# A change to a kernel

A Trainium2 kernel in Tile. Each change is traced through the code before it is run; then its result is given, and at the end why.

## The inputs

From the reference program:

~~~python
D_MODEL = 1024
BATCH = 1
SEQ = 512
DEPTH = 1
CONV_DIM = 512
CONV_WIDTH = 31
GLA_HEADS = 4
GLA_DK = 128
GLA_DV = 256
GLA_LOWRANK = 16
GLA_TAU = 16.0
GLA_CHUNK = 64
QK_DIM = GLA_HEADS * GLA_DK
V_DIM = GLA_HEADS * GLA_DV
N_BRANCH = 2
N_GROUPS = 4
EXPERTS_PER_GROUP = 8
N_EXPERTS = N_GROUPS * EXPERTS_PER_GROUP
TOP_K = 2
D_EXPERT = 512
EPS = 1e-6
N_MOD = 6
IN_SIZES = (2 * CONV_DIM, QK_DIM, QK_DIM, V_DIM, V_DIM, GLA_LOWRANK, N_BRANCH * D_MODEL)
IN_DIM = 2 * CONV_DIM + 2 * QK_DIM + 2 * V_DIM + GLA_LOWRANK + N_BRANCH * D_MODEL
kernel_name = "hybrid_conv_gla_hmoe_adaln_block"
_drawn_inputs = setup_inputs
def setup_inputs(seed: int = 0) -> dict:
    key = jax.random.key(seed)
    ks = jax.random.split(key, 32)
    f32 = jnp.float32
    L, D = DEPTH, D_MODEL
    def nrm(k, shape, scale):
        return jax.random.normal(k, shape, f32) * scale
    def gain(k, shape):
        return 1.0 + 0.05 * jax.random.normal(k, shape, f32)
    return {
        "x": jax.random.normal(ks[0], (BATCH, SEQ, D), f32),
        "c": jax.random.normal(ks[1], (BATCH, D), f32),
        "w_ada": nrm(ks[2], (L, D, N_MOD * D), 0.5 * D ** -0.5),
        "b_ada": nrm(ks[3], (L, N_MOD * D), 0.02),
        "g_norm1": gain(ks[4], (L, D)),
        "w_in": nrm(ks[5], (L, D, IN_DIM), D ** -0.5),
        "w_dw": nrm(ks[6], (L, CONV_WIDTH, 1, CONV_DIM), CONV_WIDTH ** -0.5),
        "b_dw": nrm(ks[7], (L, CONV_DIM), 0.02),
        "g_conv_ln": gain(ks[8], (L, CONV_DIM)),
        "b_conv_ln": nrm(ks[9], (L, CONV_DIM), 0.02),
        "w_conv_pw": nrm(ks[10], (L, CONV_DIM, D), CONV_DIM ** -0.5),
        "b_conv_pw": nrm(ks[11], (L, D), 0.02),
        "w_a2": nrm(ks[12], (L, GLA_LOWRANK, QK_DIM), GLA_LOWRANK ** -0.5),
        "b_a2": nrm(ks[13], (L, QK_DIM), 0.02),
        "g_gla_norm": gain(ks[14], (L, V_DIM)),
        "w_gla_o": nrm(ks[15], (L, V_DIM, D), V_DIM ** -0.5),
        "w_out": nrm(ks[16], (L, D, D), D ** -0.5),
        "g_norm2": gain(ks[17], (L, D)),
        "w_router_g": nrm(ks[18], (L, D, N_GROUPS), D ** -0.5),
        "b_router_g": nrm(ks[19], (L, N_GROUPS), 0.01),
        "w_router_e": nrm(ks[20], (L, D, N_EXPERTS), D ** -0.5),
        "b_router_e": nrm(ks[21], (L, N_EXPERTS), 0.01),
        "w1": nrm(ks[22], (L, N_EXPERTS, D, D_EXPERT), D ** -0.5),
        "w3": nrm(ks[23], (L, N_EXPERTS, D, D_EXPERT), D ** -0.5),
        "w2": nrm(ks[24], (L, N_EXPERTS, D_EXPERT, D), D_EXPERT ** -0.5),
        "w_ada_f": nrm(ks[25], (D, 2 * D), 0.5 * D ** -0.5),
        "b_ada_f": nrm(ks[26], (2 * D,), 0.02),
        "g_final": gain(ks[27], (D,)),
    }
def setup_inputs(seed=0):
    import zlib
    import numpy as np
    out = dict(_drawn_inputs(seed))
    spreads = {}
    factors = {'b_ada': 3.148,
     'g_norm1': 4.174,
     'b_dw': 8.0,
     'g_conv_ln': 6.823,
     'b_conv_ln': 23.778,
     'b_conv_pw': 23.677,
     'b_a2': 8.0,
     'g_gla_norm': 7.477,
     'g_norm2': 3.353,
     'b_router_g': 8.0,
     'b_router_e': 31.064}
    for name, (base, spread) in spreads.items():
        noise = np.random.default_rng([zlib.crc32(name.encode()), seed]).standard_normal(out[name].shape)
        drawn = base * np.exp(spread * noise) if base else spread * noise
        out[name] = __import__('jax').numpy.asarray(drawn.astype(out[name].dtype))
    for name, factor in factors.items():
        out[name] = (out[name] * factor).astype(out[name].dtype)
    return out
~~~

## The kernel

This version passes the check below. Parts that the changes do not touch are left out, as marked.

~~~python
from contextlib import ExitStack
import concourse.bass as bass
import concourse.tile as tile
from concourse import mybir
from concourse._compat import with_exitstack
from concourse.masks import make_identity
F32 = mybir.dt.float32
F32R = mybir.dt.float32r
BF16 = mybir.dt.bfloat16
I32 = mybir.dt.int32
U32 = mybir.dt.uint32
AF = mybir.ActivationFunctionType
ALU = mybir.AluOpType
PSUM = bass.MemoryType.PSUM
P = 128
S = 512
D = 1024
ND = D // P
NT = S // P
CONV = 512
NC = CONV // P
WID = 31
H = 4
DK = 128
DV = 256
RANK = 16
TAU = 16.0
NG = 4
EPG = 8
NE = NG * EPG
NR = NG + NE
NP = NE // 2
DE = 512
CAP = 64
EMPTY = 1024
EPS = 1e-6
QSCALE = DK ** -0.5
BIG = 3.0e38
OFF_Q = 2 * CONV
OFF_K = OFF_Q + H * DK
OFF_V = OFF_K + H * DK
OFF_R = OFF_V + H * DV
OFF_A1 = OFF_R + H * DV
OFF_G = OFF_A1 + RANK
CW = 256
LO_EVERY = 2
BEHIND = 150
WARM = 30, 5, 5
AHEAD = 1
NEXT = 3
DIRECT = {0: 0}
NW = 14
TAIL = [[(c, c + 256) for c in range(0, 1024, 256)], [(0, 256), (256, 512), (512, 640), (640, 768), (768, 896), (896, 1024)]]
@with_exitstack
def kernel_body(ctx: ExitStack, tc: tile.TileContext, a, dbg=None):
    nc = tc.nc
    V, A, G, T, SY = nc.vector, nc.scalar, nc.gpsimd, nc.tensor, nc.sync
    def tt(out, in0, in1, op):
        return V.tensor_tensor(out, in0, in1, op=op)
    def stt(out, in0, scalar, in1, op0, op1):
        return V.scalar_tensor_tensor(out, in0, scalar, in1, op0=op0, op1=op1)
    def split(src, hi, lo):
        A.copy(hi, src)
        tt(lo, src, hi.bitcast(F32), ALU.subtract)
    NOSYNC = mybir.DependencyInfo(mybir.DependencyClass.NoSync, mybir.DependencyReason.DATA)
    raw_ins = lambda ins: getattr(ins, "ins", ins)
    def after(ins, other):
        tc.add_manual_dep(raw_ins(ins), raw_ins(other).name, NOSYNC, reason="order")
    cp = ctx.enter_context(tc.tile_pool(name="cp", bufs=1))
    ps = ctx.enter_context(tc.tile_pool(name="ps", bufs=1, space=PSUM))
    ctx.enter_context(tc.manual_schedule(engines={mybir.EngineType.SP}))
    plo_stack, pa_stack = ExitStack(), ExitStack()
    plo = plo_stack.enter_context(tc.tile_pool(name="plo", bufs=1))
    pa = pa_stack.enter_context(tc.tile_pool(name="pa", bufs=1))
    LOW = {"raw": (4, D), "raw8": (2, 2 * D), "hi": (2, D), "lo": (3, D), "zy": (9, 512), "yc": (8, 512), "v": (4, D), "qk": (8, 512), "tmp": (4, 512), "acc": (2, D)}
    HIGH = {"sr": (4, D), "b": (4, 512), "dd": (2, 512), "mm": (2, 512), "attn": (2, 512),
            "eb": (1, 512), "kd": (1, 512), "kt": (1, 512)}
    def tl(tag, name, shape=None, dt=F32):
        n, w = LOW.get(tag) or HIGH[tag]
        return (plo if tag in LOW else pa).tile([P, w] if shape is None else list(shape), dt, tag=tag, bufs=n, name=name)
    for tag in 'acc yc raw8 zy v qk hi lo raw tmp'.split():
        tl(tag, "place_" + tag)
    def bank(tag, name):
        n = {"mm": 3, "bg": 1, "tr": 2, "g": 2}[tag]
        return ps.tile([P, 512], F32, tag=tag, bufs=n, name=name)
    rows0 = pa.tile([8, P], F32, tag="rows", bufs=4, name="rows0")
    rows1 = pa.tile([24, P], F32, tag="rows", bufs=4, name="rows1")
# ... lines 88 to 90 left out
    def load_x(t):
        xin[t] = tl("v", f"x{t}")
        SY.dma_start(xin[t], a["x"][0, t * P:(t + 1) * P, :])
    def load_ada(j):
        if j % 2 == 0 or j == ND - 1:
            whole = tl("raw8", f"adaw{j}", (P, ND, 2, P))
            adaw[j, 0], adaw[j, 1] = whole[:, 0:4], whole[:, 4:8]
        else:
            adaw[j, 0], adaw[j, 1] = (tl("raw", f"adaw{j}_{h}", (P, 4, 2, P)) for h in range(2))
        for h in range(2):
            for g in range(2):
                SY.dma_start(adaw[j, h][:, :, g, :], w_ada[:, 4 * h:4 * h + 4, g * D + j * P:g * D + (j + 1) * P])
    def load_w(j):
        wst[j] = tl("zy", f"wst{j}", (P, 2, CW))
        SY.dma_start(wst[j], w_in[:, j, 0:2 * CONV].rearrange("p (g f) -> p g f", g=2)[:, :, 0:CW])
    SY.dma_start(rows0, a["c"].rearrange("b (k p) -> (b k) p", p=P))
# ... lines 107 to 112 left out
    wa1 = pa.tile([P, ND, RANK], F32, name="wa1")
# ... lines 114 to 120 left out
    rows2 = pa.tile([WID * NC, P], F32, tag="rows", bufs=4, name="rows2")
    rows3 = pa.tile([28, P], F32, tag="rows", bufs=4, name="rows3")
    rows5 = pa.tile([24, P], F32, tag="rows", bufs=4, name="rows5")
    rows4 = pa.tile([24, P], F32, tag="rows", bufs=4, name="rows4")
    cols6 = plo.tile([P, 3, ND], F32, name="cols6")
# ... lines 126 to 138 left out
    ident = cp.tile([P, P], F32, name="ident")
    make_identity(nc, ident)
    fold = cp.tile([P, NR], F32, name="fold")
    tt(fold, ident[:, 0:NR], ident[:, 64:64 + NR], ALU.add)
    epsc = cp.tile([P, 1], F32, name="epsc")
    V.memset(epsc, EPS)
    tri = pa.tile([P, P], F32, name="tri")
    G.memset(tri, 1.0 / TAU)
    G.affine_select(tri, tri, [[1, P]], ALU.is_ge, 0.0, base=0, channel_multiplier=-1)
    onesc = plo.tile([P, P], F32, name="onesc")
    V.memset(onesc, 1.0 / CONV)
    onesr = plo.tile([P, P], F32R, name="onesr")
    A.activation(onesr, onesc, AF.Copy, scale=float(CONV))
    ones = onesr.bitcast(F32)
    upto = cp.tile([P, P], BF16, name="upto")
    G.memset(upto, 1.0)
    G.affine_select(upto, upto, [[1, P]], ALU.is_ge, 0.0, base=0, channel_multiplier=-1)
    onesb = cp.tile([P, P], BF16, name="onesb")
# ... lines 157 to 161 left out
    slotno = cp.tile([P, P], F32, name="slotno")
# ... lines 163 to 169 left out
    grp = cp.tile([P, NE], U32, name="grp")
    for q in range(NG):
        V.memset(grp[:, q * EPG:(q + 1) * EPG], q + NG)
    lvs = cp.tile([P, 8], F32, name="lvs")
# ... lines 174 to 176 left out
    for l in range(7):
        masks[l] = pa.tile([P, P], U32, name=f"mask{l}")
# ... lines 179 to 182 left out
    A.copy(wa1h, zeros)
    pt = bank("tr", "pt_c0")
    turn_c = T.transpose(pt[:, 0:ND], rows0, ident[0:ND, 0:ND])
    cact = cp.tile([P, ND], F32, name="cact")
    silu = A.activation(cact, pt[:, 0:ND], AF.Silu)
    pw = bank("bg", "warm")
    def warm(n, behind):
        for _ in range(n):
            after(T.matmul(pw, onesb, onesb.unsqueeze(1).to_broadcast([P, 4, P]), start=True, stop=True), behind)
    warm(WARM[0], turn_c)
    ssrx = pa.tile([P, 2, NT], F32, name="ssrx")
# ... lines 194 to 198 left out
        after(A.activation(junk, xin[t], AF.Square, accum_out=ssx[:, t:t + 1]), tab)
    A.activation(rx, ssx, AF.Sqrt, bias=epsc, scale=1.0 / D)
    V.reciprocal(rx, rx)
    def scale_x(c):
        for t in range(NT):
            xs = xin[t][:, c * 512:(c + 1) * 512]
            if c or t < NT - 1:
                ins = A.activation(xs, xs, AF.Copy, scale=rx[:, t:t + 1])
                if c:
                    after(ins, ufs[1 + t // 2])
            else:
                G.tensor_scalar(xs, xs, rx[:, t:t + 1], None, op0=ALU.mult)
    scale_x(0)
    chain = [None]
    uhi = cp.tile([P, ND, S], F32R, tag="U", bufs=2, name="uhi")
    ulo = cp.tile([P, ND, S], F32R, tag="U", bufs=2, name="ulo")
    pa1 = bank("g", "pa1")
    def passes(mm, o, ahi, alo, bhi, blo, first, last):
        mm(o, ahi, bhi, start=first, stop=False)
        mm(o, ahi, blo, start=False, stop=False)
        mm(o, alo, bhi, start=False, stop=last)
    sums, ufs, px = [], [], {}
    cols1 = pa.tile([P, 24], F32, name="cols1")
    g1b = pa.tile([P, ND], F32, name="g1b")
    def first_columns():
        pt = bank("tr", "pt_c1")
        T.transpose(pt[:, 0:24], rows1, ident[0:24, 0:24])
        after(V.tensor_copy(cols1, pt[:, 0:24]), sums[0][2])
        stt(g1b, cols1[:, 8:16], 1.0, cols1[:, 16:24], ALU.add, ALU.mult)
    direct = lambda j: range(ND - DIRECT.get(j, 0), ND)
    def sum_rows(j):
        ac, ac2 = (tl("zy", f"ac{j}_{i}", (P, 2 * P)) for i in range(2))
        for k in range(ND - len(direct(j))):
            w = adaw[j, k // 4][:, k % 4].rearrange("p g f -> p (g f)")
            o = (ac, ac2)[k % 2]
            if k < 2:
                ins = V.tensor_scalar(o, w, cact[:, k:k + 1], None, op0=ALU.mult)
                if sums:
                    after(ins, sums[-1][1])
            else:
                stt(o, w, cact[:, k:k + 1], o, ALU.mult, ALU.add)
        ins = tt(ac, ac, ac2, ALU.add)
        sums.append([ac, ins, ins])
    def turn(j):
        px[j] = bank("tr", f"px{j}")
        for t in range(NT):
            turned_x = T.transpose(px[j][:, t * P:(t + 1) * P], xin[t][:, j * P:(j + 1) * P], ident)
        return turned_x
    def modulation(j):
        ac = sums[j][0]
        pc = bank("g", f"pc{j}")
        for g in range(2):
            for k in direct(j):
                T.matmul(pc[:, g:g + 1], adaw[j, k // 4][:, k % 4, g], cact[:, k:k + 1], start=(g == 0 and k == direct(j)[0]), stop=False)
        for g in range(2):
            summed = T.matmul(pc[:, g:g + 1], ac[:, g * P:(g + 1) * P], ones[:, 0:1], start=(g == 0 and not direct(j)), stop=(g == 1))
        ab = pa.tile([P, 2], F32, tag="ab", bufs=2, name=f"ab{j}")
        if j == 0:
            tt(ab[:, 0:1], pc[:, 0:1], cols1[:, j:j + 1], ALU.add)
            sums[0][1] = stt(ab[:, 1:2], pc[:, 1:2], cols1[:, 16 + j:17 + j], g1b[:, j:j + 1], ALU.mult, ALU.add)
        else:
            A.activation(ab[:, 0:1], pc[:, 0:1], AF.Identity, bias=cols1[:, j:j + 1])
            A.activation(ab[:, 1:2], pc[:, 1:2], AF.Identity, bias=g1b[:, j:j + 1], scale=cols1[:, 16 + j:17 + j])
        uf = tl("qk", f"uf{j}")
        A.activation(uhi[:, j, :], px[j], AF.Identity, bias=ab[:, 0:1], scale=ab[:, 1:2])
        chain[0] = A.activation(uf, px[j], AF.Identity, bias=ab[:, 0:1], scale=ab[:, 1:2])
        G.tensor_tensor(ulo[:, j, :], uf, uhi[:, j, :].bitcast(F32), op=ALU.subtract)
        ufs.append(chain[0])
        return summed
    whi, wlo = {}, {}
    def split_w(j):
        whi[j] = tl("tmp", f"whi0_{j}", (P, 2, CW), F32R)
        wlo[j] = tl("yc", f"wlo0_{j}", (P, 2, CW), F32R)
        copy = A.copy(whi[j], wst[j])
        if j:
            after(copy, ufs[j - 1])
        G.tensor_tensor(wlo[j], wst[j], whi[j].bitcast(F32), op=ALU.subtract)
    with tc.manual_schedule(engines={mybir.EngineType.PE}):
        sum_rows(0)
        warm(WARM[1], turn(0))
        first_columns()
        warm(WARM[2], modulation(0))
        after(A.copy(wa1h[:, :, 0:RANK], wa1), ufs[0])
        G.tensor_tensor(wa1h[:, :, RANK:32], wa1, wa1h[:, :, 0:RANK].bitcast(F32), op=ALU.subtract)
        for i in range(1, 3):
            G.tensor_copy(wa1h[:, :, 32 * i:32 * i + 32], wa1h[:, :, 0:32].bitcast(F32))
        split_w(0)
        turn(1)
        acc0 = [bank("mm" if i < 3 else "bg", f"acc0_{i}") for i in range(4)]
        for j in range(ND):
            if j + 3 < ND:
                load_ada(j + 3)
                load_w(j + 3)
            elif j + 3 == ND:
                load_rows()
            if j + 1 < ND:
                sum_rows(j + 1)
            prods = [(acc0[i], whi[j][:, i // 2, i % 2 * P:(i % 2 + 1) * P], wlo[j][:, i // 2, i % 2 * P:(i % 2 + 1) * P]) for i in range(4)]
            for i, (o, wh, wl) in enumerate(prods):
                if i == NEXT and j + 1 < ND:
                    modulation(j + 1)
                    split_w(j + 1)
                T.matmul(o, wh, uhi[:, j, :], start=(j == 0), stop=False)
                T.matmul(o, wl, uhi[:, j, :], start=False, stop=False)
            if j == 1:
                scale_x(1)
            for i in range(max(j - 1, 0), j if j + 1 < ND else ND) if j else ():
                for u in (uhi, ulo):
                    T.matmul(pa1, wa1h[:, i, :], u[:, i, :], start=(i == 0 and u is uhi), stop=(i == ND - 1 and u is ulo))
            for o, wh, wl in prods:
                T.matmul(o, wh, ulo[:, j, :], start=False, stop=(j == ND - 1))
            if j + 2 < ND:
                turn(j + 2)
    modulated, chain[0] = chain[0], None
    after(A.activation(ssx[:, 0:1], epsc, AF.Tanh), modulated)
    background, rate = [], [0]
    turn, lo_v = [0], [2]
    def low_part(lo, raw, hi):
        turn[0] += 1
        (V if turn[0] % LO_EVERY < lo_v[0] else G).tensor_tensor(lo, raw, hi.bitcast(F32), op=ALU.subtract)
    class stream:
        def __init__(self):
            self.first = True
        def mm(self, *args, **kw):
            ins = T.matmul(*args, **kw)
            if self.first and chain[0] is not None:
                after(ins, chain[0])
            self.first = False
            self.last = ins
        def end(self):
            chain[0] = self.last
    def piece(src, name):
        shape = list(src.shape)
        raw = tl("raw", "raw" + name, shape)
        SY.dma_start(raw, src)
        hi = tl("hi", "hi" + name, shape, F32R)
# ... lines 335 to 345 left out
    def feature_tile(w, f, uh, ul, evac, name, tag="mm"):
        n = w.shape[1]
        so = stream()
        hi, lo = piece(w[:, :, f * P:(f + 1) * P], f"{name}{f}")
        o = bank(tag, f"fm{name}{f}")
        for k in range(n):
            passes(so.mm, o, hi[:, k, :], lo[:, k, :], uh(k), ul(k), k == 0, k == n - 1)
        so.end()
        evac(o)
    def feature_major(off, evac, tags=("mm", "mm")):
        for i in range(CW // P):
            feature_tile(w_in[:, :, off:off + CW], i, lambda k: uhi[:, k, :], lambda k: ulo[:, k, :],
                         lambda o, i=i: evac(i, o), f"w{off}_", tags[i])
    def token_major(off, evac):
        so = stream()
        os = [bank("mm", f"tm{off}_{q}") for q in range(2)]
        for kh in range(2):
            hi, lo = piece(w_in[:, 4 * kh:4 * kh + 4, off:off + CW], f"w{off}_{kh}")
            for t in range(NT):
                oh = os[t // 2][:, (t % 2) * CW:(t % 2 + 1) * CW]
                us = slice(t * P, (t + 1) * P)
                for kk in range(4):
                    k = 4 * kh + kk
                    passes(so.mm, oh, uhi[:, k, us], ulo[:, k, us], hi[:, kk, :], lo[:, kk, :],
                           k == 0 and t % 2 == 0, k == ND - 1 and t % 2 == 1)
        so.end()
        for q in range(2):
            evac(q, os[q].rearrange("p (t f) -> p t f", t=2))
    cols2 = pa.tile([P, WID * NC], F32, name="cols2")
    pt = bank("tr", "pt_c2")
    T.transpose(pt[:, 0:WID * NC], rows2, ident[0:WID * NC, 0:WID * NC])
    V.tensor_scalar(cols2, pt[:, 0:WID * NC], 0.5, None, op0=ALU.mult)
    cols3 = plo.tile([P, 28], F32, name="cols3")
    pt = bank("tr", "pt_c3")
    T.transpose(pt[:, 0:28], rows3, ident[0:28, 0:28])
    V.tensor_copy(cols3, pt[:, 0:28])
    cols4 = plo.tile([P, 24], F32, name="cols4")
    pt = bank("tr", "pt_c4")
    T.transpose(pt[:, 0:24], rows4, ident[0:24, 0:24])
    V.tensor_copy(cols4, pt[:, 0:24])
    cols5 = cp.tile([P, 24], F32, name="cols5")
    pt = bank("tr", "pt_c5")
    T.transpose(pt[:, 0:24], rows5, ident[0:24, 0:24])
    V.tensor_copy(cols5, pt[:, 0:24])
    gq = plo.tile([P, ND], F32, name="gq")
    V.tensor_scalar(gq, cols3[:, 20:28], 0.25, None, op0=ALU.mult)
    bpwh = plo.tile([P, ND], F32, name="bpwh")
    V.tensor_scalar(bpwh, cols3[:, 12:20], 0.5, None, op0=ALU.mult)
    z = [tl("zy", f"z{i}") for i in range(NC)]
    y = [tl("zy", f"y{i}") for i in range(NC)]
    def conv_taps(ct):
        wc = lambda w: cols2[:, w * NC + ct:w * NC + ct + 1]
        acc = bank("bg", f"conv{ct}")
        A.activation(acc, z[ct], AF.Identity, bias=cols3[:, ct:ct + 1], scale=wc(WID - 1))
        for w in range(WID - 2, -1, -1):
            s = WID - 1 - w
            stt(acc[:, s:], z[ct][:, 0:S - s], wc(w), acc[:, s:], ALU.mult, ALU.add)
        A.copy(y[ct], acc)
    def gate(ct, pz, pg):
        sg = tl("tmp", f"sg{ct}")
        A.activation(sg, pg, AF.Tanh, scale=0.5)
        stt(z[ct], sg, 1.0, pz, ALU.add, ALU.mult)
    gate(0, acc0[0], acc0[2])
    gate(1, acc0[1], acc0[3])
    held, gate_of = {}, [None]
# ... lines 411 to 450 left out
    def ev_q(base):
        def ev(i, o):
            for t in range(NT):
                A.activation(qb[t][:, base + i, :], o[:, t * P:(t + 1) * P], AF.Copy, scale=QSCALE)
        return ev
    def ev_k(base):
        def ev(i, o):
            for t in range(NT):
                A.copy(kb[t][:, base + i, :], o[:, t * P:(t + 1) * P])
        return ev
# ... lines 461 to 465 left out
    attn = {}
    def scores(t):
        b = held["b", t]
        at = tl("attn", f"attn{t}", (P, H, P))
        attn[t] = at
# ... lines 471 to 519 left out
        def ev_v(q, o, c=c):
            for g in range(2):
                A.copy(vt[2 * q + g][:, c * CW:(c + 1) * CW], o[:, g, :])
        token_major(OFF_V + c * CW, ev_v)
    s1 = tl("yc", "csum")
    for ct in range(1, NC):
        tt(s1, y[ct], y[0] if ct == 1 else s1, ALU.add)
    pmean = bank("tr", "pmean")
    T.matmul(pmean, onesc, s1, start=True, stop=True)
    for ct in range(NC):
# ... lines 530 to 532 left out
    for ct in range(1, NC):
        q = tl("yc", f"sq{ct}")
        A.activation(q, y[ct], AF.Square)
        tt(s2, s2, q, ALU.add)
    pvar = bank("tr", "pvar")
    T.matmul(pvar, onesc, s2, start=True, stop=True)
    rstd = pvar
# ... lines 540 to 544 left out
    for ct in range(NC):
        tt(y[ct], y[ct], rstd, ALU.mult)
        A.activation(y[ct], y[ct], AF.Silu, bias=cols3[:, 8 + ct:9 + ct], scale=cols3[:, 4 + ct:5 + ct])
        yhi.append(tl("zy", f"yhi{ct}", dt=F32R))
        ylo.append(tl("zy", f"ylo{ct}", dt=F32R))
        split(y[ct], yhi[ct], ylo[ct])
    for c in range(4):
        def ev_r(q, o, c=c):
            th = tl("tmp", f"th{c}_{q}", (P, 2, CW))
            gate_of[0] = A.activation(th, o, AF.Tanh, scale=0.5)
            for g in range(2):
                stt(sr[2 * q + g][:, c * CW:(c + 1) * CW], th[:, g, :], 1.0, o[:, g, :], ALU.add, ALU.mult)
        token_major(OFF_R + c * CW, ev_r)
    st = pa.tile([P, H, DV], F32, name="st")
    so = pa.tile([P, NT, H], F32, name="so")
    def block(t):
        b = held["b", t]
        at = attn[t]
        po = [bank("tr", f"po{t}_{i}") for i in range(2)]
        if t > 0:
            eb = tl("eb", f"eb{t}", (P, H, P))
# ... lines 566 to 572 left out
        if t + 1 < NT:
# ... lines 574 to 582 left out
            el = pa.tile([P, H], F32, tag="el", bufs=1, name=f"el{t}")
            A.activation(el, b[:, :, P - 1], AF.Exp)
            for i in range(2):
                pst = bank("g", f"pst{t}_{i}")
                for g in range(2):
# ... lines 588 to 591 left out
                    else:
                        stt(st[:, h, :], st[:, h, :], el[:, h:h + 1], pst[:, g * DV:(g + 1) * DV], ALU.mult, ALU.add)
        for h in range(H):
            jk = tl("kd", f"jk{t}_{h}", (P, DV))
# ... lines 596 to 611 left out
    for k in range(ND):
# ... lines 613 to 615 left out
        else:
            oh.append((tl("qk", f"ohi{k}", dt=F32R), tl("qk", f"olo{k}", dt=F32R)))
        pt = bank("tr", f"pot{k}")
        for t in range(NT):
            T.transpose(pt[:, t * P:(t + 1) * P], sr[t][:, k * P:(k + 1) * P], ident)
        A.activation(oh[k][0], pt, AF.Copy, scale=gq[:, k:k + 1])
        stt(oh[k][1], pt, gq[:, k:k + 1], oh[k][0].bitcast(F32), ALU.mult, ALU.subtract)
    pa_stack.close()
    pr = ctx.enter_context(tc.tile_pool(name="pr", bufs=1, side="right", reuse_waits="tile"))
    ga2r = pr.tile([P, D], F32, name="ga2r")
    SLOTS = {"rows": 1, "wo0": 2, "wo1": 2}
    def big(tag, name, shape, dt=F32):
        return pr.tile(list(shape), dt, tag=tag, bufs=SLOTS[tag], name=name)
    plate = []
    def late(tag, name, n=1, shape=(P, 512), dt=F32):
        return plate[0].tile(list(shape), dt, tag=tag, bufs=n, name=name)
# ... lines 632 to 634 left out
    def load_wo(c, k4):
        if c:
            rows = pslab.tile([P, 4, 512], F32, tag="slab", bufs=NW, name=f"woraw{k4}")
# ... lines 638 to 654 left out
    def ada_sums(src, col, name):
        def step(k2):
            if k2 == 0:
                held_acc[name] = tl("acc", f"acc_{name}")
            acc = held_acc[name]
            w = tl("raw8", f"aw_{name}{k2}", (P, 2, D))
            after(A.dma_start(w, src[:, 2 * k2:2 * k2 + 2, col:col + D]), last_gate)
            for e in range(2):
                k = 2 * k2 + e
                if k == 0:
                    V.tensor_scalar(acc, w[:, e], cact[:, 0:1], None, op0=ALU.mult)
                else:
                    stt(acc, w[:, e], cact[:, k:k + 1], acc, ALU.mult, ALU.add)
        return [lambda k=k: step(k) for k in range(ND // 2)]
    def ada_col(outs, col, name, src=w_ada):
        def finish():
            acc = held_acc[name]
            with tc.high_priority():
                for z, (out, bias, gain, order) in enumerate(outs):
# ... lines 674 to 682 left out
                    if gain is not None:
                        stt(out, out, 1.0, gain, ALU.add, ALU.mult)
        return ada_sums(src, col, name) + [finish]
    def ada_row(out, src, col, bias, gain, name):
        def finish():
# ... lines 688 to 695 left out
            for i in range(2):
# ... lines 697 to 706 left out
                else:
                    stt(out[:, cs], o, 1.0, out[:, cs], ALU.add, ALU.mult)
        return ada_sums(src, col, name) + [finish]
    a2c, b2c, afc, bfc, a2x, b2x = (cp.tile([P, ND], F32, name=n) for n in ("a2c", "b2c", "afc", "bfc", "a2x", "b2x"))
    PLAIN, DENSE = "p (k i) -> p k i", "p (i k) -> p k i"
# ... lines 712 to 721 left out
        def ev_g0(i, o, c=c):
            yc.append(tl("yc", f"yc{2 * c + i}"))
            A.activation(yc[-1], o, AF.Tanh, scale=0.5)
# ... lines 725 to 728 left out
    for c in range(4):
        hi, lo = piece(w_pw[:, :, c * CW:(c + 1) * CW], f"pw{c}")
        for i in range(2):
# ... lines 732 to 738 left out
            A.activation(o, o, AF.Identity, bias=bpwh[:, f:f + 1], scale=0.5)
            stt(yc[f], yc[f], 1.0, o, ALU.add, ALU.mult)
    th1 = []
    for c in range(4):
        def ev_g1(i, o, c=c):
            th1.append(tl("zy", f"th1_{2 * c + i}"))
            A.activation(th1[-1], o, AF.Tanh, scale=0.5)
        feature_major(OFF_G + D + c * CW, ev_g1)
    w_go = a["w_gla_o"][0].rearrange("(k p) f -> p k f", p=P)
    mhi = cp.tile([P, ND, S], F32R, tag="U", bufs=2, name="mhi")
    mlo = cp.tile([P, ND, S], F32R, tag="U", bufs=2, name="mlo")
    def ev_m(f):
        def ev(o):
            stt(th1[f], th1[f], 1.0, o, ALU.add, ALU.mult)
            tt(yc[f], yc[f], th1[f], ALU.add)
            split(yc[f], mhi[:, f, :], mlo[:, f, :])
        return ev
    for f in range(ND):
        feature_tile(w_go, f, lambda k: oh[k][0], lambda k: oh[k][1], ev_m(f), "go")
    rate[0] = len(background)
    while background:
        background.pop(0)()
    plo_stack.close()
    pb = ctx.enter_context(tc.tile_pool(name="pb", bufs=1, reuse_waits="tile"))
    hx = pb.tile([P, NT, D], F32, name="hx")
    ohs = pb.tile([P, NT, NE], BF16, name="ohs")
    posf = pb.tile([P, NT, NE], F32, name="posf")
    sp = pb.tile([P, NT, NP], F32, name="sp")
    wp = pb.tile([P, NT, NP, 4], F32R, name="wp")
    ss2 = pb.tile([P, NT, 2], F32, name="ss2")
    r2 = pb.tile([P, NT], F32, name="r2")
    gm = pb.tile([P, NT, 8], F32, name="gm")
    em = pb.tile([P, NT, 8], F32, name="em")
    first = pb.tile([P, NT, NE], BF16, name="first")
    second = pb.tile([P, NT, NE], BF16, name="second")
    lgs = pb.tile([P, NT, NG + NR], F32, name="lgs")
    sel0 = pb.tile([P, NT, 2 * P], F32R, name="sel0")
    pd = ctx.enter_context(tc.tile_pool(name="pd", bufs=1, space=bass.MemoryType.DRAM))
    rowsd = pd.tile([S, D], F32, name="rowsd")
    pslab = ctx.enter_context(tc.tile_pool(name="pslab", bufs=1, reuse_waits="tile"))
    plate_stack = ExitStack()
    plate.append(plate_stack.enter_context(tc.tile_pool(name="plate", bufs=1, reuse_waits="tile")))
# ... lines 781 to 783 left out
    def half_slab(shape, name):
        i = count[0]
        count[0] += 1
        tag = order[i] if i < len(order) else ring[(i - len(order)) % len(ring)]
        if tag == "slab":
            return pslab.tile(list(shape), F32, tag="slab", bufs=NW, name=name)
        return big(tag, name, shape)
    def loads(wts, name, tail=()):
        got = {}
        def step(key, src):
            got[key] = half_slab(src.shape, f"{name}{key[0]}{key[1]}{key[2]}")
            SY.dma_start(got[key], src)
        def rest():
            for e in range(2):
                got["w3", e, 1] = half_slab((P, 4, DE), f"{name}w3{e}1")
            for k in range(0, 4, 2):
                for e in range(2):
                    SY.dma_start(got["w3", e, 1][:, k:k + 2], wts("w3", e)[:, 4 + k:6 + k, :])
        def part(i, c0, c1):
            w = half_slab((P, 2, 4, c1 - c0), f"{name}w2part{i}")
            for e in range(2):
                got["w2", e, i] = w[:, e]
                SY.dma_start(w[:, e], wts("w2", e)[:, :, c0:c1])
# ... lines 807 to 811 left out
        steps = [lambda key=key, src=src: step(key, src) for key, src in todo]
        if len(tail) == len(TAIL[1]):
            steps[-2:] = [rest]
        return got, steps + [lambda i=i, p=p: part(i, *p) for i, p in enumerate(tail)]
# ... lines 816 to 822 left out
    def weights(p):
        while todo and count[0] < 12 * p + 8 + len(order):
            todo.pop(0)()
        return gots[p]
    for k4 in range(2):
        load_wo(1, k4)
    spare = pslab.tile([P, 4, 512], F32, tag="slab", bufs=NW, name="spare")
# ... lines 830 to 836 left out
    for _ in range(AHEAD):
# ... lines 838 to 844 left out
    def router_constants():
        tt(wrb.rearrange("p e k -> p k e"), wr[:, :, 0:NR], b2c.unsqueeze(2).to_broadcast([P, ND, NR]), ALU.mult)
        V.tensor_reduce(const, wrb, mybir.AxisListType.X, ALU.add)
        tt(wr, wr, a2c.unsqueeze(2).to_broadcast([P, ND, 64]), ALU.mult)
        ones = late("ones", "ones2", 1, (P, P))
        V.memset(ones, 1.0)
        pl = bank("g", "plgb")
        T.matmul(pl[:, 0:NR], ones, const, start=True, stop=True)
        tt(const, pl[:, 0:NR], br, ALU.add)
    half_logits, banks, outs = {}, {}, {}
    def turned(t, c):
        pt = bank("tr", f"pu{t}{c}")
        for k in range(4):
            T.transpose(pt[:, k * P:(k + 1) * P], hx[:, t, c * 512 + k * P:c * 512 + (k + 1) * P], ident)
        u2t = spare[:, (t + c) % 2].rearrange("p (k i) -> p k i", k=4)
        A.copy(u2t.rearrange("p k i -> p (k i)"), pt)
        half_logits[t, c] = u2t
    def logits_half(t, c):
        u2t = half_logits[t, c]
        pl = bank("tr", f"pl{t}{c}")
        for k in range(4):
            e = k % 2
            T.matmul(pl[64 * e:64 * e + 64, 0:P], wr[:, 4 * c + k, :], u2t[:, k, :], start=(k < 2), stop=(k >= 2), tile_position=(0, 64 * e))
        lh = late("lh", f"lh{t}{c}", 8, (P, P))
        A.copy(lh, pl[:, 0:P])
        half_logits[t, c] = lh
    def logits(t):
        banks[t] = bank("g", f"pfp{t}")
        for c in range(2):
            T.matmul(banks[t][:, 0:NR], half_logits[t, c], fold, start=(c == 0), stop=(c == 1))
    def out_pass(o, t, c, k):
        us = slice(t * P, (t + 1) * P)
        passes(T.matmul, o, mhi[:, k, us], mlo[:, k, us], wo[c, k][0], wo[c, k][1], k == 0, k == ND - 1)
    def residual(t, c):
        cs = slice(c * 512, (c + 1) * 512)
        tt(hx[:, t, cs], hx[:, t, cs], outs[t, c], ALU.add)
    def squares(t, c):
        A.activation(spare[:, 3], hx[:, t, c * 512:(c + 1) * 512], AF.Square, accum_out=ss2[:, t, c:c + 1])
    def part(t, k):
        if k == 0:
            outs[t, 1] = bank("mm", f"wo{t}_1")
        out_pass(outs[t, 1], t, 1, k)
    def rms(t):
        sq = small("sq", 1, str(t))
        tt(sq, ss2[:, t, 0:1], ss2[:, t, 1:2], ALU.add)
        A.activation(r2[:, t:t + 1], sq, AF.Sqrt, bias=epsc, scale=1.0 / D)
        V.reciprocal(r2[:, t:t + 1], r2[:, t:t + 1])
    def small(n, w, name, dt=F32):
        return late("r_" + n, f"r_{n}{name}", 2, (P, w), dt)
    def route(t):
        sm = lambda n, w, dt=F32: small(n, w, str(t), dt)
        lg = lgs[:, t, :]
        stt(lg[:, NG:NG + NR], banks[t][:, 0:NR], r2[:, t:t + 1], const, ALU.mult, ALU.add)
        lm = lms[:, t, :]
        V.max(out=gm[:, t, :], in_=lg[:, 0:2 * NG])
        gi = sm("gi", 8, U32)
        V.max_index(out=gi, in_max=gm[:, t, :], in_values=lg[:, 0:2 * NG])
# ... lines 902 to 904 left out
        V.max(out=em[:, t, :], in_=lm)
        ei = sm("ei", 8, U32)
        V.max_index(out=ei, in_max=em[:, t, :], in_values=lm)
# ... lines 908 to 911 left out
    def positions(t):
        sm = lambda n, w, dt=F32: small(n, w, str(t), dt)
        pp = banks[t][:, P:P + NE]
        for q in range(t):
            T.matmul(pp, onesb, ohs[:, q, :], start=(q == 0), stop=False)
        T.matmul(pp, upto, ohs[:, t, :], start=(t == 0), stop=True)
        d = sm("d", NE)
        tt(d, pp, ohs[:, t, :], ALU.mult)
        tt(sp[:, t, :], d[:, 0:NP], d[:, NP:NE], ALU.subtract)
        for q in range(2):
            V.tensor_scalar(sel0[:, t, q * P:(q + 1) * P], slotno, sp[:, t, q:q + 1], None, op0=ALU.is_equal)
        A.copy(posf[:, t, :], pp)
    def split_row(t):
        us = slice(t * P, (t + 1) * P)
        for c in range(2):
            row = hx[:, t, c * 512:(c + 1) * 512].rearrange("p (i k) -> p k i", k=ND)
            half = slice(us.start + c * 64, us.start + c * 64 + 64)
            hi = mhi[:, :, half]
            A.activation(hi, row, AF.Copy, scale=r2[:, t:t + 1])
            lo = mlo[:, :, half]
            u = scaled[:, t % 2, :, c * 64:c * 64 + 64]
            A.activation(u, row, AF.Copy, scale=r2[:, t:t + 1])
            G.tensor_tensor(lo, u, hi.bitcast(F32), op=ALU.subtract)
        SY.dma_start(rowsd[us], scaled[:, t % 2].rearrange("p k i -> p (k i)"))
    def token_weights(t, last):
        sm = lambda n, w: pb.tile([P, w], F32, tag="w_" + n, bufs=2, name=f"w_{n}{t}")
# ... lines 938 to 941 left out
        exp = A.activation(eg, lgs[:, t, NG:2 * NG], AF.Exp, bias=ng, accum_out=sg)
        after(exp, last)
        dv = sm("dv", 1)
        tt(dv, em[:, t, 1:2], em[:, t, 0:1], ALU.subtract)
        ed = sm("ed", 1)
        after(A.activation(ed, dv, AF.Exp), last)
        den = sm("den", 1)
        stt(den, ed, 1.0, sg, ALU.add, ALU.mult)
        w0 = sm("w0", 1)
        V.reciprocal(w0, den)
# ... lines 952 to 954 left out
        V.tensor_scalar(comb, first[:, t, :], w0, None, op0=ALU.mult)
        stt(comb, second[:, t, :], w1, comb, ALU.mult, ALU.add)
        whole = comb[:, 0:NP]
        tt(whole, whole, comb[:, NP:NE], ALU.add)
# ... lines 959 to 966 left out
    def gather(o, kk, t, sel):
        w = sel.shape[-1]
        for k2 in range(2):
            k = 2 * kk + k2
            us = slice(t * P, (t + 1) * P)
            for u in (mhi, mlo):
                T.matmul(o[:, k2 * 256:k2 * 256 + w], u[:, k, us], sel[:, t],
                         start=(t == 0 and k2 == 0 and u is mhi), stop=(t == NT - 1 and k2 == 1 and u is mlo))
    gathered = []
    def gather_first(t, kk):
        if t == 0:
            gathered.append(bank("mm" if kk else "bg", f"gxf{kk}"))
        gather(gathered[kk], kk, t, sel0)
    STEPS = {"W": part, "T": turned, "L": logits_half, "F": logits, "N": rms, "R": route, "P": positions,
             "S": split_row, "G": gather_first, "E": residual, "Q": squares}
    ORDER = """E00 E10 E20 E30 T00 W00 W01 T10 L00 W02 W03 T20 L10 W04 W05 Q00 T30 L20 W06 W07 Q10 L30 Q20 Q30
# ... lines 983 to 1000 left out
    nli = pb.tile([P, 1], I32, name="nli")
    def count_passes():
        pcn = bank("g", "pcn")
        for t in range(NT):
            T.matmul(pcn[:, 0:NE], onesb, ohs[:, t, :], start=(t == 0), stop=(t == NT - 1))
        mx = pb.tile([P, 1], F32, name="mx")
        V.tensor_reduce(mx, pcn[:, 0:NE], mybir.AxisListType.X, ALU.max)
        lv = pb.tile([P, 8], F32, name="lv")
        V.tensor_scalar(lv, lvs, mx, None, op0=ALU.is_lt)
        nl = pb.tile([P, 1], F32, name="nl")
        V.tensor_reduce(nl, lv, mybir.AxisListType.X, ALU.add)
        V.tensor_copy(nli, nl)
    plate_stack.close()
    px = ctx.enter_context(tc.tile_pool(name="px", bufs=1, reuse_waits="tile"))
    base = pb.tile([P, 1], F32, name="base")
    V.memset(base, 0.0)
    WORK = {"back": 1, "wsl": 4, "h": 3}
    def wk(tag, name, shape, dt=F32):
        return px.tile(list(shape), dt, tag=tag, bufs=WORK[tag], name=name)
    def slots(name):
        d, ok = wk("h", "slots" + name, [P, 4, P])[:, 0:2].rearrange("p i (t e) -> i p t e", t=NT)
        V.tensor_scalar(d, posf, base, None, op0=ALU.subtract)
        V.tensor_scalar(ok, d, 0.0, None, op0=ALU.is_gt)
        tt(ok, ok, ohs, ALU.mult)
        tt(d, d, ok, ALU.mult)
        tt(sp, d[:, :, 0:NP], d[:, :, NP:NE], ALU.subtract)
    def final(name, behind=None):
        rows = half_slab((P, 2, D), f"rows{name}")
        for j, col in enumerate((afc, bfc)):
            for c in range(2):
                o = bank("tr", f"prow{name}{j}{c}")
                for k in range(4):
                    T.transpose(o[:, k * P:(k + 1) * P], col[:, 4 * c + k:4 * c + k + 1].to_broadcast([P, P]), ident)
# ... lines 1034 to 1036 left out
        ss = px.tile([P, 3, NT], F32, tag="f_ss", name="ss" + name)
        r = px.tile([P, NT], F32, tag="f_r", name="r" + name)
# ... lines 1039 to 1041 left out
        def norm(t, i, c0, c1, eng):
            cs = slice(c0, c1)
            h, o = ha[t // 2][:, t % 2], out[t // 2][:, t % 2]
            A.activation(o[:, cs], hx[:, t, cs], AF.Square, scale=D ** -0.5, accum_out=ss[:, i, t:t + 1])
            eng.tensor_tensor(h[:, cs], hx[:, t, cs], rows[:, 0, cs], op=ALU.mult)
        def root(t, i):
            A.activation(r[:, t:t + 1], ss[:, i, t:t + 1], AF.Sqrt, bias=r[:, t:t + 1] if i else epsc)
        def add(i):
            stt(r, ss[:, i], epsc, ss[:, i - 1], ALU.add, ALU.add)
        def write(t, end=D):
            h, o, inv = ha[t // 2][:, t % 2], out[t // 2][:, t % 2], r[:, t:t + 1]
            V.reciprocal(inv, inv)
            if end < D:
                A.activation(o[:, end:], h[:, end:], AF.Copy, scale=inv)
                G.tensor_tensor(o[:, end:], o[:, end:], rows[:, 1, end:], op=ALU.add)
            stt(o[:, :end], h[:, :end], inv, rows[:, 1, :end], ALU.mult, ALU.add)
            for cs in (slice(0, end), slice(end, D)) if end < D and t in [0, 1, 2, 3] else [slice(0, D)]:
                SY.dma_start(a["out"][0, t * P:(t + 1) * P, cs], o[:, cs])
        return norm, add, root, write
    def slot_weights(q, pair, name, rows=False):
        pw = bank("g", f"pw{name}{q}")
        for t in range(NT):
            T.matmul(pw[:, 0:4], sel0[:, t, q * P:(q + 1) * P], pair[1][:, t], start=(t == 0), stop=(t == NT - 1))
        both = wk("wsl", f"wsl{name}{q}", [P, 2])
        w, at = both[:, 0:1], both[:, 1:2].bitcast(I32)
        V.tensor_reduce(w, pw[:, 0:2], mybir.AxisListType.X, ALU.add)
        if not rows:
            return w
        V.tensor_scalar(at, pw[:, 2:3], float(EMPTY), None, op0=ALU.add)
        return w, at
    def fetch(n, cols, name):
        both = cp.tile([P, 4, D], F32, tag="U", bufs=2, name="xg" + name)
        xg, room = both[:, 0:2], both[:, 2:4]
        wcol = {}
        for q in range(n):
            for t in range(NT):
                V.tensor_scalar(sel0[:, t, q * P:(q + 1) * P], slotno, cols(q)[0][:, t], None, op0=ALU.is_equal)
            wcol[q], at = slot_weights(q, cols(q), name, True)
            G.indirect_dma_start(xg[:, q], None, rowsd, bass.IndirectOffsetOnAxis(at.bitcast(U32), 0), bounds_check=S - 1, oob_is_err=False)
        return xg, wcol, room
    def experts(n, cols, wts, name, early=False, tail=False):
        NSL = n * P
        xts, wcol, back, res, s1s, hts, rooms = [], {}, [], [], {}, {}, []
        halves = [slice(0, 2), slice(2, 4)] if tail else [slice(0, 4)]
        def rows(ready=None):
            xt = big("rows", "xt" + name, [P, ND, 2 * P])
            xts.append(xt)
            for kk in range(ND // 2):
                if early:
                    o = gathered[kk]
                else:
                    o = bank("bg" if kk % 2 == 0 else "tr", f"gx{name}{kk}")
                    for k2 in range(2):
                        for q in range(n):
                            c = k2 * 256 + q * P
                            T.transpose(o[:, c:c + P], ready[0][:, q, (2 * kk + k2) * P:(2 * kk + k2 + 1) * P], ident)
                for k2 in range(2):
                    k = 2 * kk + k2
                    os = o[:, k2 * 256:k2 * 256 + NSL]
                    if k2 == 0:
                        last = A.activation(xt[:, k, 0:NSL], os, AF.Identity, bias=b2x[:, k:k + 1], scale=a2x[:, k:k + 1])
                    else:
                        V.tensor_scalar(xt[:, k, 0:NSL], os, a2x[:, k:k + 1], b2x[:, k:k + 1], op0=ALU.mult, op1=ALU.add)
            if early:
                for t in range(NT):
                    token_weights(t, last)
                rooms.append(cp.tile([P, 4, D], F32, tag="U", bufs=2, name="room" + name)[:, 2:4])
            else:
                wcol.update(ready[1])
                rooms.append(ready[2])
        def slot_rows(q):
            pt = bank("tr", f"pbk{name}{q}")
            for t in range(NT):
                T.transpose(pt[:, t * P:(t + 1) * P], sel0[:, t, q * P:(q + 1) * P].bitcast(F32), ident)
            b = rooms[0][:, 0, q * S:(q + 1) * S].bitcast(F32R)
            A.copy(b, pt)
            back.append(b)
            if early:
                wcol[q] = slot_weights(q, cols(q), name)
# ... lines 1121 to 1133 left out
        def turned(q):
            pt = bank("tr", f"pht{name}{q}")
            for f in range(4):
                T.transpose(pt[:, f * P:(f + 1) * P], s1s[q][:, f], ident)
            ht = hts[q] = wk("back" if tail and q == 0 else "h", f"ht{name}{q}", [P, 4, P])
            for h in halves:
                A.copy(ht[:, h], pt.rearrange("p (f s) -> p f s", f=4)[:, h])
        def outputs(q):
# ... lines 1142 to 1145 left out
            def products(c, c0, c1):
                o = prods[c] = bank("g" if tail else "mm", f"po{name}{q}{c}")[:, 0:c1 - c0]
                for f in range(4):
                    for e in range(2):
                        T.matmul(o[64 * e:64 * e + 64, :], ht[:, f, 64 * e:64 * e + 64], w["w2", e, c][:, f, :] if tail else w["w2", e, f // 2][:, f % 2, c0:c1],
                                 start=(f == 0), stop=(f == 3), tile_position=(0, 64 * e))
            def high(c, c0, c1):
                stt(prods[c], prods[c], ws, ga2r[:, c0:c1], ALU.mult, ALU.mult)
                A.copy(ohl[:, 0, c0:c1], prods[c])
            def low(c, c0, c1):
                tt(ohl[:, 1, c0:c1], prods[c], ohl[:, 0, c0:c1].bitcast(F32), ALU.subtract)
            return products, high, low
        pieces = [(0, 512), (512, D)]
        def second(q):
            steps = outputs(q)
            for c, p in enumerate(pieces):
                for f in steps:
                    f(c, *p)
        def combine(qs, c0, c1, t):
            o = bank("mm", f"pc{name}{t}{c0}{qs[0]}")[:, 0:c1 - c0]
            for z in qs:
                for i in range(2):
                    T.matmul(o, back[z][:, t * P:(t + 1) * P], res[z][:, i, c0:c1],
                             start=(z == qs[0] and i == 0), stop=(z == qs[-1] and i == 1))
            tt(hx[:, t, c0:c1], hx[:, t, c0:c1], o, ALU.add)
        def joins():
            for p in pieces:
                for t in range(NT):
                    combine(range(n), *p, t)
        def ending(behind):
            m = [outputs(0)]
            norm, add, root, write = final(f"f{name}", behind)
            def last_pair():
                layer(1, "b")
                turned(1)
                m.append(outputs(1))
            sums = {"A": (0, 512), "B": (512, 768), "C": (768, D)}
            def join(x, t):
                combine([1], *sums[x], t)
                norm(t, "ABC".index(x), *sums[x], V if (x, t) in (('A', 3), ('C', 1), ('C', 3)) else G)
            STEPS = {"M": lambda q, c: m[q][0](c, *TAIL[q][c]), "H": lambda q, c: m[q][1](c, *TAIL[q][c]), "L": lambda q, c: m[q][2](c, *TAIL[q][c]),
                     "X": last_pair, "J": lambda c, t: combine([0], 512 * c, 512 * c + 512, t), "S": lambda t: add(t), "R": lambda t: root(t, 2), "W": lambda t: write(t, (640, 640, 640, 640)[t])}
            STEPS.update({x: lambda t, x=x: join(x, t) for x in sums})
            ORDER = """M00 H00 L00 M01 H01 L01 M02 H02 J00 J01 L02 J02 J03 M03 H03 L03 J10 J11 J12 J13 X
# ... lines 1190 to 1196 left out
    NGR = NP // 2
    X = [experts(2, pair_columns(g), lambda q, g=g: weights(2 * g + q), f"g{g}_", g == 0, g == NGR - 1) for g in range(NGR)]
# ... lines 1199 to 1228 left out
    with tc.For_i(0, more):
        V.tensor_scalar(base, base, float(CAP), None, op0=ALU.add)
        slots("m")
        with tc.For_i(0, NP) as p:
            spc = px.tile([P, NT, 1], F32, tag="spc", name="spc")
            V.tensor_copy(spc, sp[:, :, bass.ds(p, 1)])
            wpc = px.tile([P, NT, 1, 4], F32R, tag="wpc", name="wpc")
# ... lines 1236 to 1247 left out
        norm, add, root, write = final("r_")
# ... lines 1249 to 1252 left out
_INS = ["x", "c", "w_ada", "b_ada", "g_norm1", "w_in", "w_dw", "b_dw", "g_conv_ln", "b_conv_ln",
# ... lines 1254 to 1256 left out
def kernel(**inputs):
# ... lines 1258 to 1262 left out
    for name in _INS:
        v = np.ascontiguousarray(inputs[name])
        arrays[f"in_{name}"] = v
        aps[name] = nc.dram_tensor(f"in_{name}", v.shape, mybir.dt.from_np(v.dtype), kind="ExternalInput").ap()
    aps["out"] = nc.dram_tensor("out_0", (1, S, D), F32, kind="ExternalOutput").ap()
# ... lines 1268 to 1272 left out
~~~

## The check

Each version is built for the chip and then run in the instruction-level simulator with its race detector on. The run must end, and the outputs must be finite and agree with the reference within bounds. A version can fail by a data race, a semaphore race, a deadlock, NaN or inf, wrong values, a read of memory that it has not written, or a refusal by the build. The simulator fills memory that was never written with NaN and refuses most reads of bytes that still belong to an earlier tile. Tile gives a tile its slot at its first write; tiles of one tag take their slots in the order in which the code first writes them, while other ready work may be reordered; a deadlock over slots is found when the kernel is built.

## Change 1, to the kernel above

~~~diff
--- before.py
+++ after.py
@@ -221,23 +221,23 @@
     cols1 = pa.tile([P, 24], F32, name="cols1")
     g1b = pa.tile([P, ND], F32, name="g1b")
     def first_columns():
-        pt = bank("tr", "pt_c1")
+        pt = bank("g", "pt_c1")
         T.transpose(pt[:, 0:24], rows1, ident[0:24, 0:24])
         after(V.tensor_copy(cols1, pt[:, 0:24]), sums[0][2])
         stt(g1b, cols1[:, 8:16], 1.0, cols1[:, 16:24], ALU.add, ALU.mult)
     direct = lambda j: range(ND - DIRECT.get(j, 0), ND)
     def sum_rows(j):
-        ac, ac2 = (tl("zy", f"ac{j}_{i}", (P, 2 * P)) for i in range(2))
-        for k in range(ND - len(direct(j))):
+        ac = tl("zy", f"ac{j}", (P, 2 * P))
+        run = running[:, 0:2 * P]
+        last = ND - len(direct(j)) - 1
+        for k in range(last + 1):
             w = adaw[j, k // 4][:, k % 4].rearrange("p g f -> p (g f)")
-            o = (ac, ac2)[k % 2]
-            if k < 2:
-                ins = V.tensor_scalar(o, w, cact[:, k:k + 1], None, op0=ALU.mult)
+            if k == 0:
+                ins = V.tensor_scalar(run, w, cact[:, k:k + 1], None, op0=ALU.mult)
                 if sums:
                     after(ins, sums[-1][1])
             else:
-                stt(o, w, cact[:, k:k + 1], o, ALU.mult, ALU.add)
-        ins = tt(ac, ac, ac2, ALU.add)
+                ins = stt(ac if k == last else run, w, cact[:, k:k + 1], run, ALU.mult, ALU.add)
         sums.append([ac, ins, ins])
     def turn(j):
         px[j] = bank("tr", f"px{j}")
@@ -274,6 +274,7 @@
             after(copy, ufs[j - 1])
         G.tensor_tensor(wlo[j], wst[j], whi[j].bitcast(F32), op=ALU.subtract)
     with tc.manual_schedule(engines={mybir.EngineType.PE}):
+        running = bank("tr", "running")
         sum_rows(0)
         warm(WARM[1], turn(0))
         first_columns()
@@ -283,7 +284,6 @@
         for i in range(1, 3):
             G.tensor_copy(wa1h[:, :, 32 * i:32 * i + 32], wa1h[:, :, 0:32].bitcast(F32))
         split_w(0)
-        turn(1)
         acc0 = [bank("mm" if i < 3 else "bg", f"acc0_{i}") for i in range(4)]
         for j in range(ND):
             if j + 3 < ND:
@@ -295,6 +295,8 @@
                 sum_rows(j + 1)
             prods = [(acc0[i], whi[j][:, i // 2, i % 2 * P:(i % 2 + 1) * P], wlo[j][:, i // 2, i % 2 * P:(i % 2 + 1) * P]) for i in range(4)]
             for i, (o, wh, wl) in enumerate(prods):
+                if i == NEXT - 1 and j + 1 < ND:
+                    turn(j + 1)
                 if i == NEXT and j + 1 < ND:
                     modulation(j + 1)
                     split_w(j + 1)
@@ -307,8 +309,6 @@
                     T.matmul(pa1, wa1h[:, i, :], u[:, i, :], start=(i == 0 and u is uhi), stop=(i == ND - 1 and u is ulo))
             for o, wh, wl in prods:
                 T.matmul(o, wh, ulo[:, j, :], start=False, stop=(j == ND - 1))
-            if j + 2 < ND:
-                turn(j + 2)
     modulated, chain[0] = chain[0], None
     after(A.activation(ssx[:, 0:1], epsc, AF.Tanh), modulated)
     background, rate = [], [0]
~~~

### Trace

1. The diff, hunk by hunk.
 - `first_columns`: `pt_c1` moves from PSUM tag "tr" (2 banks) to tag "g" (2 banks).
 - `sum_rows`: two "zy" accumulators become one "zy" tile `ac{j}` plus `run = running[:, 0:2 * P]`. The even/odd sums become one chain, and the closing `tt` goes.
 - Before `sum_rows(0)`: `running = bank("tr", "running")` is added.
 - `turn(1)` before the loop and `turn(j + 2)` at the end of each trip are removed. `turn(j + 1)` is added at `i == NEXT - 1`, which is i = 2.

2. PSUM total. `bank` gives mm 3, bg 1, tr 2, g 2, which is 8 banks. No count changes, so space is unchanged. A 256-column fp32 slice is 1 KiB of a 2 KiB bank.

3. Values in the `sum_rows` loop. `DIRECT = {0: 0}`, so `direct(j)` is `range(8, 8)`, empty for every j, and `last` = 7.
 - k = 0: `V.tensor_scalar(run, w, cact[:, 0:1], ...)` writes run without reading it.
 - k = 1..6: `stt(run, w, cact[:, k], run, mult, add)`.
 - k = 7: the output is `ac`, with `in1 = run`.
 So ac = sum over k = 0..7 of w_k * c_k, the same eight terms as before. Only the fp32 rounding order differs. `ac` is fully written, 256 columns, before `T.matmul(pc[:, g:g + 1], ac[:, g * P:(g + 1) * P], ...)` reads both halves.

4. Operand legality. Is an accumulator in PSUM legal for VectorE? The Trainium skill's PSUM page allows VectorE 4-byte writes and at most one tensor input from PSUM. Here `w` is SBUF (`raw8`/`raw`), `run` is the single PSUM tensor input, and `cact` is an SBUF pointer scalar. The output is fp32 in each case. In-place element order is the same for input and output, and 2-port modes cannot engage with a PSUM operand. Legal.

5. Consecutive chain steps read what the previous VectorE instruction wrote. The skill's Vector page warns that this needs a wait even on one engine. `running` is an ordinary tile with no critical section around it, so the framework records each read-after-write and emits the semaphores. The same holds for k = 0 of j + 1 overwriting bytes that k = 7 of j read. No unordered pair remains.

6. Who touches the `running` bank? Only VectorE, from `sum_rows(0)` up to `sum_rows(7)`, which is called in trip j = 6. If PE wrote that bank meanwhile, a collision would follow. PE writes px tiles, and two live tiles never share a bank, so the question becomes slots.

7. Tag "tr", first writes in order: pt_c0, running, px0, px1, ..., px7, then pt_c2 and later.
 - pt_c0 occupies one bank until `silu` reads it. running takes the other or the freed one, and px0 takes what remains.
 - px1 must wait for px0 to be released. Its readers are the two activations of `modulation(0)`, `uhi` and `uf`.
 - Could px1 be forced to wait for `running` by rotation? In tag "g", `pa1` lives from trip 1 past trip 7 while pc3..pc7 pass through the other bank. Slots therefore come from a free pool, and the px tiles use one bank in turn.

8. Would the old placement have needed two px banks, and does the new one need only one? On the ordered PE queue: turn(0), pt_c1, modulation(0). Trip j = 0: products for i = 0 and 1, `turn(1)` at i = 2, products i = 2, then `modulation(1)` at i = 3. px1's write needs only uf0, whose inputs (pc0, px0, cols1, g1b) come earlier on PE and VectorE. Trip 3: turn(4) waits on uf3, from modulation(3) in trip 2. Trip 6: turn(7) waits on uf6, from modulation(6) in trip 5. No PE instruction waits on a later one, so no cycle appears here.

9. Coverage of px: turn(0) is explicit, and trips 0..6 give px1..px7. Trip 7 fails `j + 1 < ND`. Each `modulation(j + 1)` at i = 3 follows `turn(j + 1)` at i = 2 in the same trip, so the dictionary key exists. The name `turn` is rebound to a list only after the loop.

10. Data for the turns. turn(1..3) read columns 128..511, scaled by `scale_x(0)`. turn(4) reads columns 512 on, scaled by `scale_x(1)`, called in trip 1. At that point `ufs` holds uf0, uf1, uf2, so index `1 + t // 2` up to 2 exists. turn(4) is now traced in trip 3, still after. It reads scaled data, with the write-to-read edge recorded.

11. Tag "g": pt_c1, pc0, pc1, pc2, pa1, pc3, ... pc1 needs pt_c1's bank.
 - That bank's reader is the `tensor_copy` into cols1, placed after `sums[0][2]`, which is now the k = 7 stt.
 - That stt precedes it and depends on neither pt_c1 nor PE beyond turn_c.
 - pa1 is first written in trip 1 after pc2 and needs pc1's bank, whose readers are modulation(1)'s activations.
 - pc3 takes pc2's bank. From there pc3..pc7 each wait for the previous one's activations.
 No cycle is found.

12. `pt_c1` contents: `T.transpose` fills columns 0:24, and only 0:24 is read. pc0 is in the other bank, and its start flag clears bits of its own bank only. Nothing accumulates in pt_c1. Closed.

13. Order edges on VectorE. `sums.append([ac, ins, ins])` holds the k = 7 instruction. `modulation(0)` replaces `sums[0][1]` with its ab stt, and `sum_rows(1)` k = 0 goes after that. Chain: sum 0, cols1 copy, g1b, ab0, sum 1. ab0 needs pc0, which needs ac0. All edges point backward. `sums` is empty on the first call, so `if sums` guards it.

14. Tag "zy", 9 slots: one tile per j fewer. The write order among wst and ac is otherwise kept. wst tiles are released by `split_w`, ac tiles by modulation. Demand only falls, so no new slot wait can form. Later z, y, yhi tiles find slots freed by the same kind of readers.

15. After the loop, pt_c2 and later "tr" tiles want two banks. `running` has its last read in sum_rows(7), which modulation(7) already needed, so its bank is released. Its k = 7 read never depends on any later tr tile.

16. Left-out lines: `load_rows` and lines 194 to 198 are not printed. The diff changes neither, and the verdict does not rest on them.

17. Weighing. No fault was found. The riskiest new access is the long-lived `running` bank in the two-bank tag "tr" while px tiles pass through the other. It is closed by `turn(j + 1)` sitting after `modulation(j)`, whose activations free px j. The remaining risk is a rounding change that reaches routing, at fp32 size. The forecast is that the version passes.

Verdict before the run: it passes the check (chance of passing: 90 in 100).

### Result

The version passed the check. It also gave the right result on a Trainium2 chip.

## Why change 1 passed

A near version deadlocked:

~~~text
DeadlockException: Deadlock detected!
Tile attn2_2624 (needed by I-2625, InstMemset from kernel.py::471) is waiting for a slot of tag 'attn' of pool 'pa' (bufs=2); all of that tag's slots are held by attn0_1805, attn1_1946.
Tile pt_c1_266 (needed by I-267, InstMatmult from kernel.py::225) is waiting for a slot of tag 'tr' of pool 'ps' (bufs=2); all of that tag's slots are held by px0_256, running_246.
If the tiles on a line above must be live at the same time, raise bufs= for their tag or give some of them another tag.
  line 1268, in kernel: with tile.TileContext(nc, schedule_with_timeline_sim=True) as tc:
~~~

From that version to this one:

~~~diff
--- before.py
+++ after.py
@@ -222,5 +222,5 @@
     g1b = pa.tile([P, ND], F32, name="g1b")
     def first_columns():
-        pt = bank("tr", "pt_c1")
+        pt = bank("g", "pt_c1")
         T.transpose(pt[:, 0:24], rows1, ident[0:24, 0:24])
         after(V.tensor_copy(cols1, pt[:, 0:24]), sums[0][2])
~~~

The tight place is tag "tr", with two banks. `running = bank("tr", "running")` holds one from `sum_rows(0)` to the last step of `sum_rows(7)`, so px0 holds the only other bank when `first_columns()` runs.

px0 is freed only after the `uhi` and `uf` activations of `modulation(0)`. These read `ab`, whose second column needs `cols1` and `g1b`, and those need the transpose into pt_c1. With `bank("tr", "pt_c1")` that transpose waits for px0 or `running`. px0 waits for pt_c1. `running` cannot end either, since `after(ins, sums[-1][1])` puts `sum_rows(1)` behind the `ab` instruction of `modulation(0)`. The near version's message shows this: pt_c1_266 waits for "tr", held by px0_256 and running_246. Its attn line is likely a consequence of the same stall.

`pt = bank("g", "pt_c1")` breaks the ring. Tag "g" has two banks, for pt_c1 and pc0, and pa1 is first written only in trip 1. Later, `turn(j + 1)` is traced after `modulation(j)`, so each px tile can reuse the single bank left.

The rule, from the task's text, is that a tile takes its slot at its first write; the message confirms the wait. Arithmetic is sound: `running` is the only PSUM tensor input of each `stt`, which the Trainium skill's PSUM page allows.

The trace in hindsight. Steps 7, 8 and 11 decided it: px tiles can pass through one "tr" bank, PE order has no backward wait, and tag "g" serves pt_c1, pc0 and pa1 in turn. The trace did not say what the pt_c1 move prevents, the ring through px0, `cols1` and `ab`; step 8 lists pt_c1 between turn(0) and modulation(0) on the PE queue, but traces slot waits only from px1 on. Its question about the old placement of the turns stays unanswered and was not run. The result settles the rounding doubt of step 17 for these inputs, and the chip run gave the right result. Step 16 set the left-out lines aside, and nothing rested on them.

To carry over. When a long-lived tile takes one bank of a two-bank PSUM tag, list every tile of that tag first written while it lives, and check that none is needed to free the tile in the remaining bank.
